# A change to a kernel

A Trainium2 kernel in raw Bass. Each change is traced through the code before it is run; then its result is given, and at the end why.

## The inputs

From the reference program:

~~~python
D_MODEL = 1024
BATCH = 1
SEQ = 256
DEPTH = 1
CTX_LEN = 256
GRID_W = 64
NORM_EPS = 1e-6
SGU_WIDTH = 1024
SGU_GROUPS = 8
SGU_GROUP_DIM = SGU_WIDTH // SGU_GROUPS
CHUNK = 128
TINY_DIM = 64
ATTN_BLOCK = 128
ROPE_BASE = 10000.0
NA_HEADS = 16
NA_HEAD_DIM = 32
NA_WIDTH = NA_HEADS * NA_HEAD_DIM
NA_ROWS = 8
NA_COLS = 16
N_EXPERTS = 64
TOP_K = 8
EXPERT_FF = 256
SHARED_FF = 256
ROUTE_SCALE = 2.5
EXPERT_BLOCK = 128
COL_U = 0
COL_V = COL_U + SGU_WIDTH
COL_TQ = COL_V + SGU_WIDTH
COL_TK = COL_TQ + TINY_DIM
COL_TV = COL_TK + TINY_DIM
COL_NQ = COL_TV + TINY_DIM
COL_NK = COL_NQ + NA_WIDTH
COL_NV = COL_NK + NA_WIDTH
COL_GA = COL_NV + NA_WIDTH
COL_GB = COL_GA + D_MODEL
IN_WIDTH = COL_GB + D_MODEL
DEPTH_2 = 2
HEAD_DIM = 64
SB_HEADS = 8
MOBA_HEADS = 8
SB_WIDTH = SB_HEADS * HEAD_DIM
MOBA_WIDTH = MOBA_HEADS * HEAD_DIM
SB_Q_BLOCK = 128
MOBA_BLOCK = 256
MOBA_TOPK = 3
MOBA_Q_CHUNK = 128
ROPE_THETA = 500000.0
ROPE_DIM = HEAD_DIM // 4
LN_EPS = 1e-5
def setup_inputs(seed=0):
    out = dict(first_inputs(seed))
    for name, value in second_inputs(seed + 1).items():
        if name != "x":
            out[name + "_2"] = value
    return out
def setup_inputs(seed=0):
    import zlib
    import numpy as np
    out = dict(_drawn_inputs(seed))
    spreads = {}
    factors = {'b_in': 4.1, 'sgu_ln_b': 8.0, 'na_rpb': 21.678}
    for name, (base, spread) in spreads.items():
        noise = np.random.default_rng([zlib.crc32(name.encode()), seed]).standard_normal(out[name].shape)
        drawn = base * np.exp(spread * noise) if base else spread * noise
        out[name] = __import__('jax').numpy.asarray(drawn.astype(out[name].dtype))
    for name, factor in factors.items():
        out[name] = (out[name] * factor).astype(out[name].dtype)
    return out
~~~

## The kernel

This version passes the check below. Parts that the changes do not touch are left out, as marked.

~~~python
from contextlib import ExitStack
import numpy as np
import concourse.bass as bass
from concourse import mybir
ALU = mybir.AluOpType
ACT = mybir.ActivationFunctionType
AX_X = mybir.AxisListType.X
F32 = mybir.dt.float32
U32 = mybir.dt.uint32
I32 = mybir.dt.int32
P = 128
D = 1024
S = 256
TT = S // P
KT = D // P
CTX = 256
GRID_W = 64
ROWS = S // GRID_W
NORM_EPS = 1e-6
LN_EPS = 1e-5
GROUPS = 8
TINY = 64
NH, NDH = 16, 32
NW = NH * NDH
NA_ROWS, NA_COLS = 8, 16
E = 64
TOP_K = 8
FF = 256
ROUTE_SCALE = 2.5
CAP = 80
XB = 4
ROUND = 3
COL_U, COL_V, COL_TQ = 0, D, 2 * D
COL_NQ = COL_TQ + 3 * TINY
COL_NK, COL_NV = COL_NQ + NW, COL_NQ + 2 * NW
COL_GA = COL_NQ + 3 * NW
COL_GB = COL_GA + D
L2 = 2
H2, DH2 = 8, 64
W2 = H2 * DH2
ROPE2 = DH2 // 4
DFF = 2816
FT = DFF // P
ALPHA = (2 * L2) ** 0.25
CHUNK = 512
MASKED = -1e30
SLOTS = 9
SLOT = 2048
ARENA = 30464
DR = 6
CONST = {}
_at = 0
for _name, _n in [("ident", P), ("ones", P), ("past01", P), ("future", P), ("own_future", P),
                  ("window", GRID_W), ("zeros", S), ("tcos", TT * 32), ("tsin", TT * 32),
                  ("pcos", TT * 8), ("psin", TT * 8), ("earlier", P), ("slot", CAP), ("expert", E), ("token", TT)]:
    CONST[_name] = (_at, _n)
    _at += _n
N_CONST = _at
def constants():
    c = np.zeros((P, N_CONST), np.float32)
    def put(name, value):
        at, n = CONST[name]
        c[:, at:at + n] = np.asarray(value, np.float32).reshape(P, n)
    q, k = np.arange(P)[:, None], np.arange(P)[None, :]
    put("ident", q == k)
    put("ones", np.ones((P, P)))
    put("past01", k < q)
    put("future", np.where(k <= q, 0.0, MASKED))
    put("own_future", np.where(k < q, 0.0, MASKED))
# ... lines 70 to 89 left out
    def __init__(self, slots):
        self.slots = list(slots)
        self.at = 0
        self.count = {s: 0 for s in self.slots}
        self.place = {}
        self.owner = {s: None for s in self.slots}
        self.before = {}
        self.in_loop = None
        self.iterations = {}
    def take(self, key):
        s = self.slots[self.at % len(self.slots)]
        assert key not in self.place, key
        self.place[key] = (s, self.count[s], 0)
        self.before[key] = [self.owner[s]] if self.owner[s] is not None else []
        self.owner[s] = key
        self.count[s] += 1
        self.at += 1
        if self.in_loop is not None:
            self.in_loop[1].append(key)
    def loop(self):
        self.in_loop = (self.at, [], dict(self.count), dict(self.owner))
# ... lines 111 to 123 left out
HEAD = [2 * j + side for side in range(P // DH2) for j in range(H2 * DH2 // P)]
ITEMS = [(t, h, CHUNK // (P * (t + 1)), P * (t + 1))
         for t in range(TT) for h in range(0, H2, CHUNK // (P * (t + 1)))]
NI = len(ITEMS)
LAST_OF_TILE = [max(i for i, it in enumerate(ITEMS) if it[0] == t) for t in range(TT)]
NA_STEPS = TT * NH
def plan():
    main, long, hold = Ring([0, 1, 2]), Ring([3, 4, 5, 6]), Ring([7])
    units = Ring(range(SLOTS))
    freed_by, sources, order = {}, {}, []
    def unit(key, job, *source):
        units.take(key)
        freed_by[key] = job
        sources[key] = source
        order.append(key)
    def chunk(key, job, *source):
        for half in range(2):
            unit(key + (half,), job, "rows", *source, half)
# ... lines 142 to 213 left out
    for t in range(TT):
        main.take(("rk", t))
    main.take(("cnt", 0))
    for i in range(2):
        hold.take(("ix", i))
# ... lines 219 to 226 left out
    def expert_step(which, down_which, turn):
        if which is not None:
            unit(("eg", which), ("gu", which), "expert", "w_e_gate")
            unit(("eu", which), ("gu", which), "expert", "w_e_up")
            main.take(("gu", which))
        if turn is not None:
            for half in range(2):
                main.take(("gT", turn, half))
        if down_which is not None:
            unit(("ed", down_which), ("yd", down_which, 1), "expert", "w_e_down")
            for n in range(2):
                long.take(("yd", down_which, n))
# ... lines 239 to 295 left out
    for pair in range(FT // 2 + 1):
        if pair < FT // 2:
            unit(("fg", pair), ("fg", 2 * pair + 1), "ff", "w_ffn_gate_2", pair * FF)
            unit(("fu", pair), ("fg", 2 * pair + 1), "ff", "w_ffn_up_2", pair * FF)
            for f in (2 * pair, 2 * pair + 1):
                main.take(("fg", f))
        if pair:
            d = pair - 1
            after = ("fg", 2 * (d + 2)) if d + 2 < FT // 2 else ("fd", 0, 0) if d + 2 == FT // 2 else ("fd", 1, 1)
            unit(("fd", d), after, "down", "w_ffn_down_2", d * FF)
    for r in (main, long, hold, units):
        r.end_loop(L2)
    banks = {**main.place, **long.place, **hold.place}
    return banks, units, freed_by, sources, order
FILL_NAMES = [("qm", 0), ("km", 0), ("vm", 0), ("gs", 0), ("gs", 1), ("gm", 0), ("gm", 1)]
FILLERS = [(name, n, t) for name, n in FILL_NAMES for t in range(TT)]
LAYER_KEYS = ("l_in", "bs", "bm", "l_wo", "fg", "fu", "fd")
DVE_STEPS_PER_LAYER = 104
def build(nc, a):
    banks, units, freed_by, sources, order = plan()
    ctx = ExitStack()
    with ctx:
        def sb(name, *dims, dt=F32):
            return ctx.enter_context(nc.sbuf_tensor(name, [P, *dims], dt))
        sems = {}
        def sem(name):
            if name not in sems:
                sems[name] = ctx.enter_context(nc.semaphore(name))
            return sems[name]
        psum = [ctx.enter_context(nc.psum_tensor(f"bank{b}", [P, CHUNK], F32)) for b in range(8)]
        bank_full = [sem(f"bank_full{b}") for b in range(8)]
        bank_free = [sem(f"bank_free{b}") for b in range(8)]
        landed = [sem(f"weights_landed{s}") for s in range(SLOTS)]
        ring = sb("weight_ring", SLOTS, SLOT)
        const = sb("const", N_CONST)
        x = sb("x", TT, D)
        cols = sb("cols", 440)
        arena = sb("arena", ARENA)
        token_of = sb("token_of", E + 1, dt=U32)
        token_now = sb("token_now", ROUND, dt=U32)
        row_of = sb("row_of", TT * TOP_K, dt=U32)
        top_e = sb("top_e", TT * TOP_K, dt=U32)
        counts = sb("counts", E + 1, dt=I32)
        def k(name, *dims):
            at, n = CONST[name]
            v = const[:, at:at + n]
            return v
        class Columns:
            def __init__(self):
                self.at = 0
            def take(self, n):
                self.at += n
                assert self.at <= 440
                return cols[:, self.at - n:self.at]
        cc = Columns()
        c_col = cc.take(2 * KT)
        sc_col = cc.take(2 * KT)
        ada_b = cc.take(48)
        mod = cc.take(96)
        gain = cc.take(2 * KT)
        mixA = cc.take(2 * KT)
        in_b = cc.take(8)
        bs = cc.take(GROUPS)
        small = cc.take(64)
        cols_na = cc.take(NA_STEPS), cc.take(NA_STEPS)
        mbn, mbs = cc.take(TT * H2), cc.take(TT * H2)
        w_of, pos_of, row_f = (cc.take(TT * TOP_K) for _ in range(3))
        lnm, lnv = cc.take(2 * TT), cc.take(2 * TT)
        def area(at, *dims):
            n = int(np.prod(dims))
            assert at + n <= ARENA
            v = arena[:, at:at + n]
            if len(dims) == 2:
                return v.rearrange("p (a b) -> p a b", b=dims[1])
            if len(dims) == 3:
                return v.rearrange("p (a b c) -> p a b c", b=dims[1], c=dims[2])
            return v
        posb = area(0, NH, DR, GRID_W)
        ga, gb, mg = area(0, TT, D), area(2048, TT, D), area(4096, TT, D)
        hT = area(6144, KT, 2 * S)
        oaT, mT = area(6144, KT, S), area(8192, KT, S)
        xn, cn = area(10240, TT, D), area(12288, TT, D)
# ... lines 378 to 396 left out
        rt_b = area(7680, E)
        score, biased, rep_, wt = (area(7744 + 128 * i, TT, E) for i in range(4))
        top = area(8256, TT, 8)
        pos = area(8272, TT, E)
        over = area(8400, TT, E)
# ... lines 402 to 417 left out
        es, rw, wT_ = area(26624, 2, CHUNK), area(27648, 2, CHUNK), area(28672, 2, CHUNK)
        rope = area(29696, 4, 128)
        fh = area(2048, FT, S)
        silu = area(26624, 2, S)
        def bank(key):
            return psum[banks[key][0]]
        def wait_bank(eng, key, it=0):
            b, n, per = banks[key]
            if n or per:
                eng.wait_ge(bank_free[b], n + it * per)
        def wait_full(eng, key, it=0):
            b, n, per = banks[key]
            eng.wait_ge(bank_full[b], n + 1 + it * per)
        def wait_out(eng, key, it=0):
            b, n, per = banks[key]
            eng.wait_ge(bank_free[b], n + 1 + it * per)
        def full(ins, key):
            ins.then_inc(bank_full[banks[key][0]], 1)
        def out(ins, key):
            ins.then_inc(bank_free[banks[key][0]], 1)
        def wait_around(eng, first, key, it):
            wait_out(eng, first)
            b, n, per = banks[key]
            assert n + 1 > per
            eng.wait_ge(bank_free[b], n + 1 - per + it * per)
        def wait_weights(eng, key, it=0):
            s, n, per = units.place[key]
            eng.wait_ge(landed[s], 16 * (n + 1 + it * per))
        def w(key, rows_, cols_):
            s = units.place[key][0]
            return ring[:, s, 0:rows_ * cols_].rearrange("p (k n) -> p k n", n=cols_)
        pieces = [(COL_TQ, 3 * TINY, ("tiny", 3)), (COL_NV, CHUNK, ("nv", 3))]
        for name, col in (("v", COL_V), ("u", COL_U), ("ga", COL_GA), ("gb", COL_GB)):
            for n in range(2):
                pieces.append((col + n * CHUNK, CHUNK, (name, n, 1)))
        piece_of = {p[2][:-1]: i for i, p in enumerate(pieces)}
        def wait_piece(eng, i):
            eng.wait_ge(sem(f"bias_landed{i % 2}"), 16 * (i // 2 + 1))
        block = ctx.enter_context(nc.Block())
        def overflow(eng, body):
            eng.wait_ge(sem("counts_ready"), 1)
            most = eng.value_load(counts[0:1, E:E + 1], min_val=0, max_val=S)
            with eng.If(most > CAP):
                done = eng.alloc_register(f"over_done_{eng.engine.name}")
                eng.reg_mov(done, 0)
                with eng.Fori(0, E) as e:
                    n = eng.value_load(counts[0:1, bass.ds(e, 1)], min_val=0, max_val=S)
                    with eng.If(n > CAP):
                        body(e, eng.snap(done, min_val=0, max_val=E - 1))
                        eng.reg_add(done, done, 1)
        @block.sync
        def _(sp):
            def load(key, it=0):
                s = units.place[key][0]
                for before in units.before[key]:
                    back = before[0] == "previous iteration"
                    job = freed_by[before[1] if back else before]
                    at = (it - 1) if back else it
                    if not back and units.iterations.get(before) != units.iterations.get(key):
                        at = units.iterations.get(before, 1) - 1
                    b, n, per = banks[job]
                    if back:
                        assert n + 1 > per, (key, job)
                    sp.wait_ge(bank_full[b], n + 1 + at * per)
                    if not isinstance(at, int):
                        sp.sem_inc(sem("slots_freed"), 1)
                kind, *src = sources[key]
                if kind == "rows":
                    name, col, half = src
                    m = a[name][it] if name.endswith("_2") else a[name]
                    dst = w(key, 4, CHUNK)
                    view = m[half * CHUNK:(half + 1) * CHUNK, col:col + CHUNK]
                elif kind == "half":
                    name, col = src
                    m = a[name][it] if name.endswith("_2") else a[name]
                    dst, view = w(key, 4, CHUNK), m[:, col:col + CHUNK]
                elif kind == "tiny":
                    dst, view = w(key, KT, 3 * TINY), a["w_in"][:, COL_TQ:COL_NQ]
                elif kind == "ff":
                    name, col = src
                    m = a[name][it] if name.endswith("_2") else a[name]
                    dst, view = w(key, KT, FF), m[:, col:col + FF]
                elif kind == "down":
                    name, row = src
                    m = a[name][it] if name.endswith("_2") else a[name]
                    dst, view = w(key, 2, D), m[row:row + FF, :]
                else:
                    which = key[1]
                    e = it if it is not None else 0
                    if which == "last":
                        e = E - 1
                    elif which == "first":
                        e = 0
                    else:
                        e = it * ROUND + which + (0 if src[0] == "w_e_down" else 1)
                    view = a[src[0]][e].rearrange("(p k) n -> p k n", p=P)
                    dst = w(key, 2, D) if src[0] == "w_e_down" else w(key, KT, FF)
                    sp.dma_start(dst, view).then_inc(landed[s], 16)
                    return
                sp.dma_start(dst, view.rearrange("(k p) n -> p k n", p=P)).then_inc(landed[s], 16)
            def is_expert(key):
                return key[0] in ("eg", "eu", "ed")
            sp.dma_start(x[:, :, :], a["x"].rearrange("(t p) d -> p t d", p=P)).then_inc(sem("x_landed"), 16)
            sp.dma_start(cn, a["ctx"].rearrange("(t p) d -> p t d", p=P)).then_inc(sem("ctx_landed"), 16)
            for key in order:
                if key[0] not in LAYER_KEYS and (not is_expert(key) or key[1] == "first"):
                    load(key)
            with sp.Fori(0, (E - 1) // ROUND) as it:
                for key in order:
                    if is_expert(key) and key[1] in range(ROUND):
                        load(key, it)
            load(("ed", "last"))
            def loads(e, done):
                sp.wait_ge(sem("over_tensor"), 6 * done + 1)
                for j, (name, rows_, cols_) in enumerate((("w_e_gate", KT, FF), ("w_e_up", KT, FF), ("w_e_down", 2, D))):
                    sp.dma_start(ring[:, j, :].rearrange("p (k n) -> p k n", n=cols_),
                                 a[name][e].rearrange("(k p) n -> p k n", p=P)).then_inc(sem("over_landed"), 16)
            overflow(sp, loads)
            with sp.Fori(0, L2) as layer:
                for key in order:
                    if key[0] in LAYER_KEYS:
                        load(key, layer)
            sp.wait_ge(sem("x_new"), TT + 2 * TT * L2)
            sp.dma_start(a["out"].rearrange("(t p) d -> p t d", p=P), x[:, :, :]).then_inc(sem("stored"), 16)
            sp.wait_ge(sem("stored"), 16)
        @block.gpsimd
        def _(pool):
            def bcast(name, at, n):
                return bass.AP(tensor=a[name].tensor, offset=at, ap=[[0, P], [1, n]])
            s = sem("small_landed")
            pool.dma_start(c_col, a["c_cols"]).then_inc(s, 16)
            pool.dma_start(ada_b, a["b_ada_cols"]).then_inc(s, 16)
            pool.dma_start(gain, a["gains"]).then_inc(s, 16)
            pool.dma_start(in_b, a["b_in_cols"]).then_inc(s, 16)
            pool.dma_start(bs, a["b_s_cols"]).then_inc(s, 16)
            pool.dma_start(const[:, :], a["consts"]).then_inc(s, 16)
            for i, (col, n, _) in enumerate(pieces[:2]):
                pool.dma_start(bias[:, i, 0:n], bcast("b_in", col, n)).then_inc(sem(f"bias_landed{i}"), 16)
            width = 2 * NA_COLS - 1
            table = NH * (2 * NA_ROWS - 1) * width
            pool.dma_start(a["rpb_copies"], bass.AP(tensor=a["na_rpb"].tensor, offset=0, ap=[[0, GRID_W], [1, table]]))\
                .then_inc(sem("copies_stored"), 16)
            pool.wait_ge(sem("copies_stored"), 16)
            for half in range(2):
                first = NA_ROWS - 1 - (TT - 1) * 2 - half
                for r in range(DR):
                    pool.dma_start(
                        posb[half * GRID_W:(half + 1) * GRID_W, :, r, :],
                        bass.AP(tensor=a["rpb_copies"].tensor, offset=(first + r) * width + NA_COLS - 1,
                                ap=[[table - 1, GRID_W], [(2 * NA_ROWS - 1) * width, NH], [1, GRID_W]]),
                    ).then_inc(sem("posb_landed"), 16)
            pool.dma_start(ln_g, bcast("sgu_ln_g", 0, D)).then_inc(sem("sgu_landed"), 16)
            pool.dma_start(ln_b, bcast("sgu_ln_b", 0, D)).then_inc(sem("sgu_landed"), 16)
            pool.dma_start(wsT, a["w_sT"]).then_inc(sem("sgu_landed"), 16)
            pool.dma_start(w_tiny[0:TINY, :], a["tiny_w_o"]).then_inc(sem("sgu_landed"), 16)
            pool.wait_ge(s, 16 * 6)
            pool.wait_ge(sem("posb_landed"), 16 * 2 * DR)
# ... lines 575 to 587 left out
            def gather(e, slot):
                nc.gpsimd.tensor_copy(token_now[0:CAP, slot:slot + 1], token_of[0:CAP, bass.ds(e, 1)])\
                    .then_inc(sem("token_now_ready"), 1)
                pool.wait_ge(sem("token_now_ready"), e + 1)
                pool.sem_inc(sem("gathers_begun"), 1)
                nc.gpsimd.indirect_dma_start(
                    out=xg[0:CAP, slot, :], out_offset=None, in_=a["h2_rows"],
                    in_offset=bass.IndirectOffsetOnAxis(ap=token_now[0:CAP, slot:slot + 1], axis=0),
                ).then_inc(sem(f"gathered{slot}"), 16)
            pool.wait_ge(sem("h2_stored"), 16)
# ... lines 598 to 612 left out
            for i in range(TT * TOP_K):
                if i >= 4:
                    pool.wait_ge(sem("row_added"), i - 3)
                nc.gpsimd.indirect_dma_start(
                    out=back[:, i % 4, :], out_offset=None, in_=a["expert_rows"].rearrange("e c d -> (e c) d"),
                    in_offset=bass.IndirectOffsetOnAxis(ap=row_of[:, i:i + 1], axis=0),
                ).then_inc(sem(f"returned{i % 4}"), 16)
            with pool.Fori(0, L2) as layer:
                pool.wait_ge(sem("x_new"), TT + 2 * TT * layer)
                for j, name in enumerate(("ln_mix_g_2", "ln_mix_b_2", "ln_ffn_g_2", "ln_ffn_b_2")):
                    row = a[name][layer]
                    pool.dma_start(ln[:, j, :], row.partition_broadcast(P)).then_inc(sem("ln_landed"), 16)
        def wait_weights_of_item(eng, i, it):
            if i < NI:
                eng.wait_ge(sem("stick_weights"), NI * it + i + 1)
            else:
                wait_out(eng, ("sc", i), it)
        @block.tensor
        def _(pe):
            mm = nc.tensor.matmul
            def turn(dst, src, m=P):
                return nc.tensor.transpose(dst, src, k("ident")[0:m, 0:m])
            def turns(key, pieces_, it=0):
                wait_bank(pe, key, it)
                for j, src in enumerate(pieces_):
                    last = turn(bank(key)[0:src.shape[1], j * P:(j + 1) * P], src)
                full(last, key)
            def turn_tiles(key, src, g, it=0):
                turns(key, [src[:, t, (2 * g + j) * P:(2 * g + j + 1) * P] for j in range(2) for t in range(TT)], it)
            def token_major(key, left, t, units_, kts, it=0, cols_=CHUNK, done=True):
                wait_bank(pe, key, it)
                n = 0
                for uk in units_:
                    wait_weights(pe, uk, it)
                    wv = w(uk, kts, cols_)
                    for j in range(kts):
                        last = mm(bank(key)[:, 0:cols_], left[:, n, t * P:(t + 1) * P], wv[:, j, :],
                                  start=(n == 0), stop=(n == kts * len(units_) - 1))
                        n += 1
                full(last, key)
            def feature_major(key, right, tokens, units_, fts, it=0):
                wait_bank(pe, key, it)
                for s_, f in enumerate(fts):
                    for n in range(KT):
                        uk = units_[n // 4]
                        if s_ == 0 and n % 4 == 0:
                            wait_weights(pe, uk, it)
                        last = mm(bank(key)[:, s_ * tokens:(s_ + 1) * tokens],
                                  w(uk, 4, CHUNK)[:, n % 4, f * P:(f + 1) * P], right[:, n, 0:tokens],
                                  start=(n == 0), stop=(n == KT - 1))
                full(last, key)
            def both(key):
                return [key + (0,), key + (1,)]
            def modulation(job, chunks):
                wait_bank(pe, job)
                for i, n in enumerate(chunks):
                    for u in both(("ada", n)):
                        wait_weights(pe, u)
                    for f in range(4):
                        for kt in range(KT):
                            at = 2 * (4 * i + f)
                            last = mm(bank(job)[:, at:at + 2], w(("ada", n, kt // 4), 4, CHUNK)[:, kt % 4, f * P:(f + 1) * P],
                                      sc_col[:, 2 * kt:2 * kt + 2], start=(kt == 0), stop=(kt == KT - 1))
                full(last, job)
# ... lines 677 to 804 left out
            def gate_up(key, right, gk, uk, f, f_in_unit, it=0):
                wait_bank(pe, key, it)
                for j, unit_key in enumerate((gk, uk)):
                    wait_weights(pe, unit_key, it)
                    for kt in range(KT):
                        last = mm(bank(key)[:, j * S:(j + 1) * S], w(unit_key, KT, FF)[:, kt, f_in_unit * P:(f_in_unit + 1) * P],
                                  right[:, kt, :], start=(kt == 0), stop=(kt == KT - 1))
                full(last, key)
            pe.wait_ge(sem("chosen"), TT)
            for t in range(TT):
# ... lines 815 to 818 left out
                full(last, ("rk", t))
            wait_bank(pe, ("cnt", 0))
            for t in range(TT):
                last = mm(bank(("cnt", 0))[:, 0:E], k("ones"), rep_[:, t, :], start=(t == 0), stop=(t == TT - 1))
            full(last, ("cnt", 0))
            for i, batches in enumerate((range(1), range(1, E // XB))):
                wait_bank(pe, ("ix", i))
# ... lines 826 to 849 left out
            def turn_rows(which, slot, it=0):
                for half in range(2):
                    key = ("gT", which, half)
                    wait_bank(pe, key, it)
                    for j in range(4):
                        src = xg[0:CAP, slot, :].rearrange("c (p k) -> c k p", k=KT)[:, 4 * half + j, :]
                        last = turn(bank(key)[:, j * CAP:(j + 1) * CAP], src, CAP)
                    full(last, key)
            def expert_hidden(which, slot, it=0):
                key = ("gu", which)
                wait_bank(pe, key, it)
                for j, u in enumerate(("eg", "eu")):
                    wait_weights(pe, (u, which), it)
                    wv = w((u, which), KT, FF).rearrange("p k (m f) -> p k f m", f=2)
                    for f in range(2):
                        at = (2 * j + f) * CAP
                        for kt in range(KT):
                            last = mm(bank(key)[:, at:at + CAP], wv[:, kt, f, :], xgT[:, slot, kt * CAP:(kt + 1) * CAP],
                                      start=(kt == 0), stop=(kt == KT - 1))
                full(last, key)
            def expert_down(which, slot, it=0):
                wait_weights(pe, ("ed", which), it)
                for n in range(2):
                    key = ("yd", which, n)
                    wait_bank(pe, key, it)
                    for f in range(2):
                        last = mm(bank(key)[0:CAP, :], hid[:, slot, f * CAP:(f + 1) * CAP],
                                  w(("ed", which), 2, D)[:, f, n * CHUNK:(n + 1) * CHUNK], start=(f == 0), stop=(f == 1))
                    full(last, key)
            pe.wait_ge(sem("gathered0"), 16)
            turn_rows("first", 0)
            for half in range(2):
                wait_out(pe, ("gT", "first", half))
            expert_hidden("first", 0)
            pe.wait_ge(sem("gathered1"), 16)
            turn_rows("second", 1)
            with pe.Fori(0, (E - 1) // ROUND) as it:
                for j in range(ROUND):
                    for half in range(2):
                        if j:
                            wait_out(pe, ("gT", j - 1, half), it)
                        else:
                            wait_around(pe, ("gT", "second", half), ("gT", ROUND - 1, half), it)
                    expert_hidden(j, (j + 1) % ROUND, it)
                    s_ = (j + 2) % ROUND
                    pe.wait_ge(sem(f"gathered{s_}"), 16 * (it + (2 if s_ < 2 else 1)))
                    turn_rows(j, s_, it)
                    if j:
                        wait_out(pe, ("gu", j - 1), it)
                    else:
                        wait_around(pe, ("gu", "first"), ("gu", ROUND - 1), it)
                    expert_down(j, j, it)
            wait_out(pe, ("gu", ROUND - 1), (E - 1) // ROUND - 1)
            expert_down("last", 0)
            def products(e, done):
                pe.wait_ge(sem("over_landed"), 48 * (done + 1))
                pe.wait_ge(sem("over_vector"), 6 * done + 1)
                for f in range(2):
                    for j in range(2):
                        wv = ring[:, j, :].rearrange("p (k n) -> p k n", n=FF)
                        for kt in range(KT):
                            last = mm(psum[f][:, j * S:(j + 1) * S], wv[:, kt, f * P:(f + 1) * P], h2T[:, kt, :],
                                      start=(kt == 0), stop=(kt == KT - 1))
                    last.then_inc(sem("over_tensor"), 1)
                pe.wait_ge(sem("over_vector"), 6 * done + 3)
                wv = ring[:, 2, :].rearrange("p (k n) -> p k n", n=D)
                for n in range(2):
                    for t in range(TT):
                        for f in range(2):
                            last = mm(psum[2 + 2 * n + t][:, :], ffs[:, f, t * P:(t + 1) * P],
                                      wv[:, f, n * CHUNK:(n + 1) * CHUNK], start=(f == 0), stop=(f == 1))
                        last.then_inc(sem("over_tensor"), 1)
            for n in range(2):
                wait_out(pe, ("yd", "last", n))
            pe.sem_inc(sem("over_tensor"), 1)
            overflow(pe, products)
            with pe.Fori(0, L2) as layer:
                pe.wait_ge(sem("x_new"), TT + 2 * TT * layer)
                for g in range(4):
                    turn_tiles(("l_xT", g), x, g, layer)
                for g in range(4):
                    wait_out(pe, ("l_xT", g), layer)
                for name in ("qs", "ks"):
                    for p in range(2):
                        feature_major((name, p), xT, S, both(("l_in", name)), (2 * p, 2 * p + 1), layer)
                for t in range(TT):
                    token_major(("vs", t), xT, t, both(("l_in", "vs")), 4, layer)
                for name in ("qs", "ks", "vs"):
                    for p in range(2):
                        wait_out(pe, (name, p), layer)
                for i in range(2 * NI + 2):
                    if i < 2 * NI:
                        b = i // NI
                        if i == NI:
                            for name in ("qmT", "kmT"):
# ... lines 945 to 1029 left out
        def _(act):
            A = nc.scalar.activation
# ... lines 1032 to 1101 left out
            def silus(job, it=0):
                for f in range(2):
                    wait_full(act, (job, f), it)
                    A(act_ff[:, f, :], bank((job, f))[:, 0:S], ACT.Silu).then_inc(sem("silu_done"), 1)
# ... lines 1106 to 1108 left out
            def rows_out(which, slot, it=0):
                wait_full(act, ("gT", which, 0), it)
                out(A(xgT[:, slot, 0:4 * CAP], bank(("gT", which, 0))[:, 0:4 * CAP], ACT.Copy), ("gT", which, 0))
            def silu_of(which, slot, it=0):
                wait_full(act, ("gu", which), it)
                A(sil[:, slot, :], bank(("gu", which))[:, 0:2 * CAP], ACT.Silu).then_inc(sem("sil_done"), 1)
            def output(which, slot, it, row):
                act.wait_ge(sem(f"rows_stored{slot}"), 16 * (it + 1))
                wait_full(act, ("yd", which, 0), it)
                out(A(ys[0:CAP, slot, 0:CHUNK], bank(("yd", which, 0))[0:CAP, :], ACT.Copy), ("yd", which, 0))
                for n in range(2):
                    wait_out(act, ("yd", which, n), it)
                act.dma_start(a["expert_rows"][row], ys[0:CAP, slot, :]).then_inc(sem(f"rows_stored{slot}"), 16)
            for s_ in range(ROUND):
                act.sem_inc(sem(f"rows_stored{s_}"), 16)
            rows_out("first", 0)
            silu_of("first", 0)
# ... lines 1126 to 1131 left out
            output("last", 0, (E - 1) // ROUND, E - 1)
            def silus_over(e, done):
                for f in range(2):
                    act.wait_ge(sem("over_tensor"), 6 * done + 2 + f)
                    A(act_ff[:, f, :], psum[f][:, 0:S], ACT.Silu).then_inc(sem("over_scalar"), 1)
            overflow(act, silus_over)
            act.wait_ge(sem("sums3"), 1)
            A(small[:, 34:36], small[:, 32:34], ACT.Sqrt).then_inc(sem("roots3"), 1)
# ... lines 1140 to 1204 left out
        def _(dve):
            V = nc.vector
            own = sem("vector_step")
            count = [0, 0, 0]
            def step(ins, it=0):
                ins.then_inc(own, 1)
                count[0] += 1
                return ins
            def settle(it=None):
                dve.wait_ge(own, count[0] if it is None else count[0] + it * count[2])
            def rms(src, at, slot):
                for t in range(TT):
                    step(V.tensor_tensor_reduce(junk[:, 0:D], src[:, t, :], src[:, t, :], 1.0 / D, NORM_EPS,
                                                ALU.mult, ALU.add, small[:, at + t:at + t + 1]))
                    settle()
# ... lines 1220 to 1235 left out
            def add_bias(key, f0, nf):
                out(V.tensor_tensor(m3[:, f0:f0 + nf, :], bank(key)[:, 0:2 * nf].rearrange("p (f w) -> p f w", w=2),
                                    ada_b[:, f0:f0 + nf].unsqueeze(2).to_broadcast([P, nf, 2]), ALU.add), key)
                wait_out(dve, key)
# ... lines 1240 to 1254 left out
            def biased_out(key, dst, n=CHUNK, lo=0):
                wait_full(dve, key)
                i = piece_of[key[:-1]]
                wait_piece(dve, i)
                out(V.tensor_tensor(dst, bank(key)[:, lo:n], bias[:, i % 2, lo:n], ALU.add), key)
# ... lines 1260 to 1271 left out
            for t in range(TT):
# ... lines 1273 to 1275 left out
                def table(name):
                    tab = k(name)[:, t * 32:(t + 1) * 32].rearrange("p (a f) -> p a f", f=16)
                    return tab
# ... lines 1279 to 1282 left out
                settle()
                step(V.tensor_tensor(x1, tmp[0], tmp[1], ALU.subtract))
                last = V.tensor_tensor(x2, tmp[2], tmp[3], ALU.add)
                if t == 0:
# ... lines 1287 to 1301 left out
            def na_out(t):
                dve.wait_ge(sem("na_summed"), NH * (t + 1))
                step(V.reciprocal(cols_na[1][:, t * NH:(t + 1) * NH], cols_na[1][:, t * NH:(t + 1) * NH]))
                settle()
                out(V.tensor_tensor(ob[:, t, :].rearrange("p (h d) -> p h d", d=NDH),
                                    bank(("nO", t))[:, :].rearrange("p (h d) -> p h d", d=NDH),
                                    cols_na[1][:, t * NH:(t + 1) * NH].unsqueeze(2).to_broadcast([P, NH, NDH]),
                                    ALU.mult), ("nO", t))
# ... lines 1310 to 1348 left out
            for t in range(TT):
                step(V.tensor_scalar(v_[:, t, :], v_[:, t, :], small[:, 52 + 2 * t:53 + 2 * t], small[:, 20 + t:21 + t],
                                     ALU.subtract, ALU.mult))
                settle()
                step(V.tensor_tensor(v_[:, t, :], v_[:, t, :], ln_g, ALU.mult))
# ... lines 1354 to 1416 left out
                                              ALU.mult, ALU.add, small[:, 24 + t:25 + t])
                if t == 0:
                    step(last)
                    settle()
            last.then_inc(sem("sums2"), 1)
            dve.wait_ge(sem("roots2"), 1)
            step(V.reciprocal(small[:, 26:28], small[:, 26:28]))
            settle()
            for t in range(TT):
                step(V.scalar_tensor_tensor(out=h2[:, t, :], in0=x[:, t, :], scalar=small[:, 26 + t:27 + t],
                                            in1=rows[:, 2, :], op0=ALU.mult, op1=ALU.mult))
                settle()
                V.tensor_tensor(h2[:, t, :], h2[:, t, :], rows[:, 3, :], ALU.add).then_inc(sem("h2_ready"), 1)
            dve.wait_ge(sem("router_landed"), 32)
            for t in range(TT):
                wait_out(dve, ("rt", t))
                step(V.tensor_tensor(biased[:, t, :], score[:, t, :], rt_b, ALU.add))
                settle()
                step(V.max(top[:, t, :], biased[:, t, :]))
                settle()
                step(V.match_replace(rep_[:, t, :], top[:, t, :], biased[:, t, :], MASKED))
                settle()
                step(V.tensor_tensor(rep_[:, t, :], rep_[:, t, :], biased[:, t, :], ALU.not_equal))
                settle()
                step(V.tensor_tensor_reduce(wt[:, t, :], rep_[:, t, :], score[:, t, :], 1.0, 0.0, ALU.mult, ALU.add,
                                            small[:, 28 + t:29 + t]))
                settle()
                step(V.reciprocal(small[:, 30 + t:31 + t], small[:, 28 + t:29 + t]))
                settle()
                step(V.tensor_scalar(wt[:, t, :], wt[:, t, :], small[:, 30 + t:31 + t], ROUTE_SCALE, ALU.mult, ALU.mult))
                V.max_index(top_e[:, t * TOP_K:(t + 1) * TOP_K], top[:, t, :], biased[:, t, :]).then_inc(sem("chosen"), 1)
            dve.wait_ge(sem("chosen"), TT)
            for t in range(TT):
                wait_full(dve, ("rk", t))
                out(V.scalar_tensor_tensor(out=pos[:, t, :], in0=bank(("rk", t))[:, 0:E], scalar=1.0, in1=rep_[:, t, :],
                                           op0=ALU.add, op1=ALU.mult), ("rk", t))
            wait_full(dve, ("cnt", 0))
            step(V.tensor_reduce(small[:, 36:37], bank(("cnt", 0))[:, 0:E], AX_X, ALU.max))
            out(V.tensor_copy(counts[:, 0:E], bank(("cnt", 0))[:, 0:E]), ("cnt", 0))
            step(V.memset(token_of[:, :], 0))
            settle()
            V.tensor_copy(counts[:, E:E + 1], small[:, 36:37]).then_inc(sem("counts_ready"), 1)
            for t in range(TT):
                wait_out(dve, ("rk", t))
            def onehots(b):
                for t in range(TT):
                    if b >= ROUND and b - ROUND >= 1:
                        dve.wait_ge(sem("onehot_used"), b - ROUND)
                    elif b == ROUND:
                        dve.wait_ge(sem("slots_found"), 1)
                    V.tensor_tensor(onehot[:, b % ROUND, t * XB * CAP:(t + 1) * XB * CAP].rearrange("p (e c) -> p e c", e=XB),
                                    k("slot").unsqueeze(1).to_broadcast([P, XB, CAP]),
                                    pos[:, t, XB * b:XB * (b + 1)].unsqueeze(2).to_broadcast([P, XB, CAP]),
                                    ALU.is_equal).then_inc(sem("onehot_ready"), 1)
            onehots(0)
            dve.wait_ge(sem("slots_found"), 1)
            out(V.tensor_copy(token_of[0:CAP, 0:XB], bank(("ix", 0))[0:CAP, 0:XB]), ("ix", 0))
            for b in range(1, E // XB):
                onehots(b)
            dve.wait_ge(sem("slots_found"), 2)
            out(V.tensor_copy(token_of[0:CAP, XB:E], bank(("ix", 1))[0:CAP, XB:E]), ("ix", 1))
            for f in range(2):
                dve.wait_ge(sem("silu_done"), f + 1)
                out(V.tensor_tensor(ffs[:, f, :], act_ff[:, f, :], bank(("shg", f))[:, S:2 * S], ALU.mult), ("shg", f))
            for t in range(TT):
                at = t * TOP_K
                step(V.tensor_copy(row_f[:, at:at + TOP_K], top_e[:, at:at + TOP_K]))
                step(V.tensor_scalar(over[:, t, :], pos[:, t, :], float(CAP), None, ALU.is_gt))
            settle()
            for t in range(TT):
                step(V.tensor_tensor(over[:, t, :], over[:, t, :], wt[:, t, :], ALU.mult))
                for j in range(TOP_K):
                    at = t * TOP_K + j
                    for src, dst in ((pos, pos_of), (wt, w_of)):
                        step(V.scalar_tensor_tensor(out=biased[:, t, :],
                                                    in0=k("expert"), scalar=row_f[:, at:at + 1], in1=src[:, t, :],
                                                    op0=ALU.is_equal, op1=ALU.mult, accum_out=dst[:, at:at + 1]))
                        settle()
            step(V.scalar_tensor_tensor(out=row_f, in0=row_f, scalar=float(CAP), in1=pos_of, op0=ALU.mult, op1=ALU.add))
            step(V.tensor_scalar(pos_of, pos_of, float(CAP), None, ALU.is_le))
            settle()
            step(V.tensor_tensor(w_of, w_of, pos_of, ALU.mult))
# ... lines 1499 to 1502 left out
                for t in range(TT):
                    wait_full(dve, ("shd", n, t))
                    out(V.tensor_copy(y[:, t, n * CHUNK:(n + 1) * CHUNK], bank(("shd", n, t))[:, :]), ("shd", n, t))
            for n in range(2):
                for t in range(TT):
                    wait_out(dve, ("shd", n, t))
            def rows_out(which, slot, it=0):
                wait_full(dve, ("gT", which, 1), it)
                out(V.tensor_copy(xgT[:, slot, 4 * CAP:], bank(("gT", which, 1))[:, 0:4 * CAP]), ("gT", which, 1))
            def hidden(which, slot, e, it=0):
                dve.wait_ge(sem("sil_done"), e + 1)
                out(V.tensor_tensor(hid[:, slot, :], sil[:, slot, :], bank(("gu", which))[:, 2 * CAP:4 * CAP], ALU.mult),
                    ("gu", which))
            def output(which, slot, it=0):
                dve.wait_ge(sem(f"rows_stored{slot}"), 16 * (it + 1))
                wait_full(dve, ("yd", which, 1), it)
                out(V.tensor_copy(ys[0:CAP, slot, CHUNK:], bank(("yd", which, 1))[0:CAP, :]), ("yd", which, 1))
            rows_out("first", 0)
            hidden("first", 0, 0)
            rows_out("second", 1)
            with dve.Fori(0, (E - 1) // ROUND) as it:
                for j in range(ROUND):
                    hidden(j, (j + 1) % ROUND, it * ROUND + j + 1, it)
                    rows_out(j, (j + 2) % ROUND, it)
                    output(j, j, it)
            output("last", 0, (E - 1) // ROUND)
            dve.sem_inc(sem("over_vector"), 1)
            def sums(e, done):
                for f in range(2):
                    dve.wait_ge(sem("over_scalar"), 2 * done + f + 1)
                    V.tensor_tensor(ffs[:, f, :], act_ff[:, f, :], psum[f][:, S:2 * S], ALU.mult)\
                        .then_inc(sem("over_vector"), 1)
                for n in range(2):
                    for t in range(TT):
                        c = slice(n * CHUNK, (n + 1) * CHUNK)
                        dve.wait_ge(sem("over_tensor"), 6 * done + 4 + 2 * n + t)
                        V.scalar_tensor_tensor(out=y[:, t, c], in0=psum[2 + 2 * n + t][:, :], scalar=over[:, t, bass.ds(e, 1)],
                                               in1=y[:, t, c], op0=ALU.mult, op1=ALU.add).then_inc(sem("over_vector"), 1)
                dve.wait_ge(sem("over_vector"), 6 * done + 7)
            overflow(dve, sums)
            for i in range(TT * TOP_K):
                t = i // TOP_K
                dve.wait_ge(sem(f"returned{i % 4}"), 16 * (i // 4 + 1))
                if i % TOP_K:
                    dve.wait_ge(sem("row_added"), i)
                V.scalar_tensor_tensor(out=y[:, t, :], in0=back[:, i % 4, :], scalar=w_of[:, i:i + 1], in1=y[:, t, :],
                                       op0=ALU.mult, op1=ALU.add).then_inc(sem("row_added"), 1)
            dve.wait_ge(sem("row_added"), TT * TOP_K)
            for t in range(TT):
                step(V.tensor_tensor(y[:, t, :], y[:, t, :], rows[:, 1, :], ALU.mult))
                settle()
                step(V.tensor_tensor(x[:, t, :], x[:, t, :], y[:, t, :], ALU.add))
                settle()
            for t in range(TT):
                last = V.tensor_tensor_reduce(junk[:, 0:D], x[:, t, :], x[:, t, :], 1.0 / D, NORM_EPS,
                                              ALU.mult, ALU.add, small[:, 32 + t:33 + t])
                if t == 0:
                    step(last)
                    settle()
            last.then_inc(sem("sums3"), 1)
            dve.wait_ge(sem("roots3"), 1)
            step(V.reciprocal(small[:, 34:36], small[:, 34:36]))
            settle()
            dve.wait_ge(sem("fin_landed"), 16)
            for t in range(TT):
                V.scalar_tensor_tensor(out=x[:, t, :], in0=x[:, t, :], scalar=small[:, 34 + t:35 + t],
                                       in1=fin_g, op0=ALU.mult, op1=ALU.mult).then_inc(sem("x_new"), 1)
            dve.wait_ge(sem("x_new"), TT)
            before = count[0]
            count[2] = DVE_STEPS_PER_LAYER
            with dve.Fori(0, L2) as layer:
                def layer_norm(jobs, g, b, which):
                    for n in range(2):
                        for t in range(TT):
                            c = slice(n * CHUNK, (n + 1) * CHUNK)
                            wait_full(dve, (jobs, n, t), layer)
                            out(V.scalar_tensor_tensor(out=x[:, t, c], in0=x[:, t, c], scalar=ALPHA,
                                                       in1=bank((jobs, n, t))[:, :], op0=ALU.mult, op1=ALU.add), (jobs, n, t))
                    for n in range(2):
                        for t in range(TT):
                            wait_out(dve, (jobs, n, t), layer)
                    for t in range(TT):
                        for n in range(2):
                            step(V.bn_stats(small[:, 40 + 6 * n:46 + 6 * n], x[:, t, n * CHUNK:(n + 1) * CHUNK]))
                        settle(layer)
                        dve.sem_inc(sem("stats_read"), 1)
                        step(V.bn_aggr(lnm[:, 2 * t:2 * t + 2], small[:, 40:52]))
                        settle(layer)
# ... lines 1591 to 1598 left out
                    for t in range(TT):
                        step(V.tensor_scalar(x[:, t, :], x[:, t, :], lnm[:, 2 * t:2 * t + 1], lnv[:, 2 + t:3 + t],
                                             ALU.subtract, ALU.mult))
                        settle(layer)
                        step(V.tensor_tensor(x[:, t, :], x[:, t, :], g, ALU.mult))
# ... lines 1604 to 1613 left out
                def rotate(which, t):
                    v3 = qk[:, which, t, :].rearrange("p (h d) -> p h d", d=DH2)
                    half = ROPE2 // 2
                    x1, x2 = v3[:, :, 0:half], v3[:, :, half:ROPE2]
                    def table(name):
                        return k(name)[:, t * half:(t + 1) * half].unsqueeze(1).to_broadcast([P, H2, half])
                    tmp = [rope[:, j, 0:H2 * half].rearrange("p (h f) -> p h f", f=half) for j in range(4)]
                    for j, (src, name) in enumerate(((x1, "pcos"), (x2, "psin"), (x2, "pcos"), (x1, "psin"))):
                        step(V.tensor_tensor(tmp[j], src, table(name), ALU.mult))
                    settle(layer)
                    step(V.tensor_tensor(x1, tmp[0], tmp[1], ALU.subtract))
                    V.tensor_tensor(x2, tmp[2], tmp[3], ALU.add).then_inc(sem("roped"), 1)
                def filler_out(i):
# ... lines 1627 to 1644 left out
                def heads_of(ap, nh):
                    return ap.rearrange("p (h k) -> p h k", h=nh)
                def stick_b(i):
# ... lines 1648 to 1658 left out
                    for j in range(nh):
                        back = slice((j + 1) * keys - 1, j * keys - 1 if j else None, -1)
                        step(V.tensor_tensor_scan(r_[:, back], e_[:, back], k("zeros")[:, 0:keys], 0.0, ALU.add, ALU.add))
                    settle(layer)
                    out(V.tensor_tensor(r_, z, r_, ALU.subtract), ("sc", i))
                    wait_out(dve, ("sc", i), layer)
                    diag = heads_of(r_, nh)[:, :, keys - P:keys]
                    V.tensor_tensor(diag, diag, k("own_future").unsqueeze(1).to_broadcast([P, nh, P]), ALU.add)\
                        .then_inc(sem("log_weights"), 1)
                def block_max(i):
                    t, h0, nh, keys = ITEMS[i]
                    key = ("sc", NI + i)
                    wait_full(dve, key, layer)
                    diag = heads_of(bank(key)[:, :], nh)[:, :, keys - P:keys]
                    step(V.tensor_tensor(diag, diag, k("future").unsqueeze(1).to_broadcast([P, nh, P]), ALU.add))
                    settle(layer)
                    hh = t * H2 + h0
                    step(V.tensor_reduce(mbn[:, hh:hh + nh], heads_of(bank(key)[:, :], nh), AX_X, ALU.max))
                    settle(layer)
                    V.tensor_scalar(mbn[:, hh:hh + nh], mbn[:, hh:hh + nh], -1.0, None, ALU.mult).then_inc(sem("mb_max"), 1)
# ... lines 1679 to 1727 left out
def kernel(**inputs):
    import concourse.bacc as bacc
    from concourse.bass_utils import run_bass_kernel_spmd
    def arr(name):
        return np.asarray(inputs[name])
    def columns(v):
        return v.reshape(-1, P).T
# ... lines 1735 to 1756 left out
    for name, value in data.items():
        value = np.ascontiguousarray(value)
        arrays["in_" + name] = value
        handles[name] = nc.dram_tensor("in_" + name, value.shape, mybir.dt.from_np(value.dtype), kind="ExternalInput").ap()
    handles["out"] = nc.dram_tensor("out_0", (S, D), F32, kind="ExternalOutput").ap()
    handles["rpb_copies"] = nc.dram_tensor("rpb_copies", (GRID_W, data["na_rpb"].size), F32, kind="Internal").ap()
    handles["h2_rows"] = nc.dram_tensor("h2_rows", (S, D), F32, kind="Internal").ap()
    handles["expert_rows"] = nc.dram_tensor("expert_rows", (E, CAP, D), F32, kind="Internal").ap()
# ... lines 1765 to 1768 left out
~~~

## The check

Each version is built for the chip and then run in the instruction-level simulator with its race detector on. The run must end, and the outputs must be finite and agree with the reference within bounds. A version can fail by a data race, a semaphore race, a deadlock, NaN or inf, wrong values, a read of memory that it has not written, or a refusal by the build. The simulator fills memory that was never written with NaN and refuses most reads of bytes that still belong to an earlier tile.

## Change 1, to the kernel above

~~~diff
--- before.py
+++ after.py
@@ -27,7 +27,7 @@
 TOP_K = 8
 FF = 256
 ROUTE_SCALE = 2.5
-CAP = 80
+CAP = 65
 XB = 4
 ROUND = 3
 COL_U, COL_V, COL_TQ = 0, D, 2 * D
@@ -335,7 +335,7 @@
         token_now = sb("token_now", ROUND, dt=U32)
         row_of = sb("row_of", TT * TOP_K, dt=U32)
         top_e = sb("top_e", TT * TOP_K, dt=U32)
-        counts = sb("counts", E + 1, dt=I32)
+        counts = sb("counts", 2 * E + 1, dt=I32)
         def k(name, *dims):
             at, n = CONST[name]
             v = const[:, at:at + n]
@@ -458,13 +458,10 @@
             eng.wait_ge(sem("counts_ready"), 1)
             most = eng.value_load(counts[0:1, E:E + 1], min_val=0, max_val=S)
             with eng.If(most > CAP):
-                done = eng.alloc_register(f"over_done_{eng.engine.name}")
-                eng.reg_mov(done, 0)
                 with eng.Fori(0, E) as e:
                     n = eng.value_load(counts[0:1, bass.ds(e, 1)], min_val=0, max_val=S)
                     with eng.If(n > CAP):
-                        body(e, eng.snap(done, min_val=0, max_val=E - 1))
-                        eng.reg_add(done, done, 1)
+                        body(e, eng.value_load(counts[0:1, bass.ds(e + E + 1, 1)], min_val=0, max_val=E - 1))
         @block.sync
         def _(sp):
             def load(key, it=0):
@@ -529,9 +526,13 @@
             load(("ed", "last"))
             def loads(e, done):
                 sp.wait_ge(sem("over_tensor"), 6 * done + 1)
+                sp.sem_inc(sem("slots_freed"), 1)
+                sp.wait_ge(sem("over_landed"), 48 * done + 16)
+                sp.sem_inc(sem("slots_freed"), 1)
                 for j, (name, rows_, cols_) in enumerate((("w_e_gate", KT, FF), ("w_e_up", KT, FF), ("w_e_down", 2, D))):
                     sp.dma_start(ring[:, j, :].rearrange("p (k n) -> p k n", n=cols_),
                                  a[name][e].rearrange("(k p) n -> p k n", p=P)).then_inc(sem("over_landed"), 16)
+            sp.sem_inc(sem("over_landed"), 16)
             overflow(sp, loads)
             with sp.Fori(0, L2) as layer:
                 for key in order:
@@ -902,7 +903,7 @@
             wait_out(pe, ("gu", ROUND - 1), (E - 1) // ROUND - 1)
             expert_down("last", 0)
             def products(e, done):
-                pe.wait_ge(sem("over_landed"), 48 * (done + 1))
+                pe.wait_ge(sem("over_landed"), 48 * done + 64)
                 pe.wait_ge(sem("over_vector"), 6 * done + 1)
                 for f in range(2):
                     for j in range(2):
@@ -1454,6 +1455,12 @@
             step(V.tensor_reduce(small[:, 36:37], bank(("cnt", 0))[:, 0:E], AX_X, ALU.max))
             out(V.tensor_copy(counts[:, 0:E], bank(("cnt", 0))[:, 0:E]), ("cnt", 0))
             step(V.memset(token_of[:, :], 0))
+            wait_out(dve, ("cnt", 0))
+            step(V.tensor_scalar(biased[:, 0, :], counts[:, 0:E], float(CAP), None, ALU.is_gt))
+            settle()
+            step(V.tensor_tensor_scan(biased[:, 1, :], biased[:, 0, :], k("zeros")[:, 0:E], 0.0, ALU.add, ALU.add))
+            settle()
+            step(V.tensor_tensor(counts[:, E + 1:], biased[:, 1, :], biased[:, 0, :], ALU.subtract))
             settle()
             V.tensor_copy(counts[:, E:E + 1], small[:, 36:37]).then_inc(sem("counts_ready"), 1)
             for t in range(TT):
@@ -1539,6 +1546,7 @@
                         V.scalar_tensor_tensor(out=y[:, t, c], in0=psum[2 + 2 * n + t][:, :], scalar=over[:, t, bass.ds(e, 1)],
                                                in1=y[:, t, c], op0=ALU.mult, op1=ALU.add).then_inc(sem("over_vector"), 1)
                 dve.wait_ge(sem("over_vector"), 6 * done + 7)
+                dve.sem_inc(sem("expert_added"), 1)
             overflow(dve, sums)
             for i in range(TT * TOP_K):
                 t = i // TOP_K
~~~

### Trace

1. The hunks in order.
 - `CAP` goes from 80 to 65, which resizes the `slot` constant, the one-hot rows, `xgT`, `hid`, `sil`, `expert_rows` and the threshold in `most > CAP`.
 - `counts` grows from 65 to 129 int32 columns.
 - `overflow` drops the `over_done_` register and reads `done` from `counts[e + E + 1]`.
 - `loads` gains a wait on `over_landed` and two increments of `slots_freed`; SP adds 16 to `over_landed` beforehand.
 - `products` now waits for `48 * done + 64`.
 - DVE gains a wait and three steps that fill `counts[:, E + 1:]`, with `biased` as scratch.
 - `sums` increments a new semaphore, `expert_added`.

2. CAP = 65, shapes. In `turn_rows`, four blocks `j*CAP:(j+1)*CAP` end at column 260 of 512, inside one bank. In `expert_hidden` the last block starts at (2+1)*65 = 195 and ends at 260. `silu_of` reads 0:130 and `hidden` reads 130:260, which matches `at = (2*j+f)*CAP`. `expert_down` writes 65 partitions. The transpose uses `k("ident")[0:65, 0:65]` on a 65-partition source; all is fp32, so an odd count leaves no half-word (the Trainium skill's PSUM page limits that fault to 1- and 2-byte elements). Partitions 0-64 touch three quadrants, the same three that 0-79 touched.

3. CAP = 65, the constant table. `CONST` offsets are computed in sequence, so `expert` and `token` shift by 15 columns together with the host array. The `put("slot", ...)` line lies in the left-out part of `constants`. One-hot: `t*XB*CAP` is 260 columns per tile, and the view is `p (e c)` with c = 65, matching `k("slot")`. Other CAP-sized areas in the left-out lines can only shrink at their fixed offsets.

4. CAP = 65, rows beyond the capacity. `row_f = row_f*CAP + pos_of` and `pos_of <= CAP` zeroes the weight of an overflowing pick. The final conversion to `row_of` is in lines 1499 to 1502, which are left out.

5. Space, in bytes per partition. `const` has 1394 columns before, 1379 after: 5516 bytes. The ring is 9*2048*4 = 73728, `arena` 121856, `x` 8192, `cols` 1760. `token_of` 260, `token_now` 12, `row_of` 64, `top_e` 64, `counts` 516. The sum is 211968, against about 212,800, leaving about 800. The printed allocations fit; the growth is 196 net.

6. The new DVE block. Are the bytes of `counts[:, 0:E]` written before they are read? The copy carries `out(..., ("cnt", 0))`, and the new `wait_out(dve, ("cnt", 0))` waits for that increment. The comparison reads int32 and writes fp32 0/1 into `biased[:, 0, :]`; `settle()` follows. The scan takes `k("zeros")[:, 0:E]`, 64 of 256 columns, adds from 0.0 and gives the inclusive sum in `biased[:, 1, :]`; `settle()` follows. The subtraction gives the exclusive sum into 64 columns 65..128 as int32, and the existing `settle()` stands before the copy that raises `counts_ready`. An engine passing `counts_ready >= 1` therefore sees all 129 columns. All operands are in SBUF and start at partition 0, so no quadrant mismatch arises.

7. `biased` as scratch. Its last reader is `max_index`, which increments `chosen`; DVE waits `chosen >= TT` earlier. Its next writer is the `accum_out` loop, which comes after later settles. The step count rises by three outside the layer loop, and `count[0]` is tallied in Python, so `settle` stays consistent; `DVE_STEPS_PER_LAYER` is not affected.

8. `done` by table. For overflowing experts at, say, e = 5 and e = 40, the inclusive sums are 1 and 2 and the exclusive ones 0 and 1. The load index reaches 63+65 = 128, the last column. Values stay at most 63, as `max_val=E - 1` demands.

9. `over_landed`. With no overflow it rises to 16 and nothing waits on it. With overflow: done 0 waits 16 (met), three DMAs bring 64, and `products` waits 0+64. At done 1, SP waits 48+16 = 64, the DMAs bring 112, and `products` waits 112. Each wait needs the complete sum of the DMAs then in flight, so partial completions cannot meet it. `over_tensor`: the PE seeds 1, then adds 2+4 per expert, so done 1 waits 7, after every product. `expert_added` and the two `slots_freed` increments meet no printed wait.

10. Does anything order the overflow's ring use against the layer loads? SP leaves `overflow(sp, loads)` after issuing the last overflow expert's DMAs into slots 0, 1, 2, and goes straight to `load(key, layer)`. Its waits are `bank_full` of the slots' previous owners, in the plan. The overflow products do not increment `bank_full`, and the first nine consecutive units of the layer cover all nine slots. For layer 0 a "previous iteration" wait asks for n+1-per, a count reached before the loop. So nothing printed makes SP wait for the last `products` or for the DMAs of the last `loads`. If an overflow happens, a layer load can overwrite ring slots still being filled or read: a data race.

11. Is that body entered? It needs `most > 65`. The average load is 256*8/64 = 32 tokens per expert. By step 10 the race would also show at CAP 80 if a count exceeded 80; the passing version implies that the maximum is at most 80. Whether it lies in 66..80 depends on routing data not computable from the print. The value 65 is neither round nor a tile size, which fits a bound set at the largest observed count; the rewritten overflow code fits instead a body that gets executed.

12. Without overflow, the other engines' changed lines are inert: the `If` is skipped by all four engines on the same `counts[0:1, E:E+1]`, and SP's single increment of 16 disturbs nothing. No wait was removed along with the register.

13. Weighing. On the path without overflow everything closes; the new read of `counts` at columns E+1.. is made only inside the `If`, and it is ordered by the wait on `counts_ready`. On the overflow path the unordered ring writes of step 10 would be met as a data race. The forecast leans to a pass, with a maximum load of at most 65 judged more likely than not; the main alternative is B.

Verdict before the run: it passes the check (chance of passing: 57 in 100).

### Result

The version failed with a data race.

~~~text
RaceCondition: Single-core race (core 0)
WRITE(weight_ring) without proper synchronization with prior op WRITE(weight_ring) that updates over_landed to 32, but this WRITE only waited on over_landed >= 16. Both are SDMA packets (numbered per (queue, engine) ring, over the whole run, in the order their producers registered them): prior is packets on HWDGE queue of SP (qSPDynamicHW) engines 0,1,2,3,4,5,6,7,8,9,10,11,12,13,14,15 (#254 on engine 0); current is packets on HWDGE queue of SP (qSPDynamicHW) engines 0,1,2,3,4,5,6,7,8,9,10,11,12,13,14,15 (#257 on engine 0): same ring (engine 0), but no packet from #254 up to (not including) #25 [cut]
Prior Instruction I-320 :  SP DMACopy out=[dt.float32@weight_ring_set:[[18432, 128], [256, 8], [1, 256]], R64[SP_bcreg0_lo:SP_bcreg0_hi]] in=[dt.float32@in_w_e_gate_set:R[SP_tmp_318][[256, 128], [32768, 8], [1, 256]], R64[SP_bcreg0_lo:SP_bcreg0_hi]] queue=qSPDynamicHW mode=Copy oob_is_err=True cce_op=AluOpType.bypass single_packet=False ant_dge_precooked=True  update:S[over_landed]+=16
Current Instruction I-347 :  SP DMACopy out=[dt.float32@weight_ring_set:[[18432, 128], [512, 4], [1, 512]], R64[SP_bcreg0_lo:SP_bcreg0_hi]] in=[dt.float32@in_w_in_2_set:R[SP_tmp_345][[5120, 128], [655360, 4], [1, 512]], R64[SP_bcreg0_lo:SP_bcreg0_hi]] queue=qSPDynamicHW mode=Copy oob_is_err=True cce_op=AluOpType.bypass single_packet=False ant_dge_precooked=True  update:S[weights_landed0]+=16
~~~

## Trying a fix

Step 10 found it. I-320 is the gate load of overflow expert `done` 0, which takes `over_landed` from 16 to 32; I-347 is the layer load into slot 0, with only the 16 waited for. The message is cut at "#25". `loads` needs a closing wait on the products.

~~~diff
--- before.py
+++ after.py
@@ -533,4 +533,6 @@
                     sp.dma_start(ring[:, j, :].rearrange("p (k n) -> p k n", n=cols_),
                                  a[name][e].rearrange("(k p) n -> p k n", p=P)).then_inc(sem("over_landed"), 16)
+                sp.wait_ge(sem("over_tensor"), 6 * done + 7)
+                sp.sem_inc(sem("slots_freed"), 1)
             sp.sem_inc(sem("over_landed"), 16)
             overflow(sp, loads)
~~~

The PE seeds 1 and adds six per expert, so `6 * done + 7` is reached only after the last ring read of that expert. `products` first waited for all three loads, so layer loads then follow both the writes and the reads. No cycle arises: the products need nothing later from SP. The remaining risk is a second fault on the overflow path, for instance in a left-out area overlap or in the clamping of `row_of`; a pass is likelier. Chance of passing: 80 in 100.

The patched version passed the check.

The run confirms that the closing wait in `loads`, with the increment of `slots_freed` after it, is enough; the two were not tried apart, and no printed wait reads `slots_freed`. The run does not cover a chip, where the patched version was not run. It cures the fault. Between experts the order is unchanged, since `6 * done + 7` equals the next trip's opening `6 * done + 1`. Only the start of the layer loads after the last overflow expert is held back. The feared second fault on the overflow path did not show.

## Why change 1 failed

A buffer may be refilled only after its previous writes have landed and its last reads have finished. Inside the loop each trip's opening waits supply that for the trip before; the last trip has no successor. Before the change the same gap stood in `loads`, and what protected it was very likely that no count exceeded 80, so the body was skipped.

A chip is exposed too: the Trainium skill's DMA page says that two DMAs through one engine are not ordered in their writes, and the PE could still be reading the slot. Actual corruption was not run.

The trace in hindsight. Step 10 found the race. Step 11 left open whether the body runs: it read 65 as fitting a bound "set at the largest observed count", without evidence, and the rewritten overflow code as fitting the opposite. Step 13 took the first reading and turned it into a pass. The printed change argued the other way: it rewrites `done`, adds a table, a wait on `over_landed` and `slots_freed` increments, all for a body that matters only when `most > CAP`, while lowering `CAP`. The actual counts cannot be computed from the print, but the weight belonged on the body being entered.

Step 11 also works from a maximum of at most 80, which it infers from the race of step 10 and the passing kernel. The result supports that: that kernel has the same gap after its last trip, and the checker reports the gap once the body runs. The result adds that some count exceeds 65.

Step 9's arithmetic holds: 16, 64, 112.

To carry over. When a change makes a runtime branch easier to enter, judge the branch body as executed unless the data rule it out, and check that the last trip of its loop, not just each earlier one, is waited for before anything reuses the buffer.
